# A change to a kernel

A Trainium2 kernel in raw Bass. Each change is traced through the code before it is run; then its result is given, and at the end why.

## The inputs

From the reference program:

~~~python
D_MODEL = 1024
BATCH = 1
SEQ = 1024
DEPTH = 1
PLE_DIM = 256
EXPAND = 2
D_MIX = EXPAND * D_MODEL
D_HGRN = D_MIX // 2
D_FOX = D_MIX - D_HGRN
HGRN_HEAD_DIM = 128
HGRN_HEADS = D_HGRN // HGRN_HEAD_DIM
FOX_HEAD_DIM = 64
FOX_HEADS = D_FOX // FOX_HEAD_DIM
HGRN_CHUNK = 32
FOX_BLOCK = 128
NORM_EPS = 1e-6
D_IN = 4 * D_HGRN + 4 * D_FOX + FOX_HEADS
SPLIT_POINTS = tuple(D_HGRN * j for j in range(1, 5)) + tuple(4 * D_HGRN + D_FOX * j for j in range(1, 5))
DEPTH_2 = 2
GRID_W = 64
CTX_LEN = 256
N_MIXERS = 2
HEAD_DIM = 64
N_HEADS = D_MODEL // HEAD_DIM
A_KV_HEADS = 4
A_GROUPS = N_HEADS // A_KV_HEADS
A_WINDOW = 128
A_BLOCK = 128
A_INNER = N_HEADS * HEAD_DIM
A_KV_DIM = A_KV_HEADS * HEAD_DIM
A_IN_DIM = 2 * A_INNER + 2 * A_KV_DIM
B_KH_MAX = 8
B_KW = 16
B_QW = 16
B_REG_W = 2 * B_KW
B_INNER = N_HEADS * HEAD_DIM
B_IN_DIM = 4 * B_INNER
ROPE_BASE = 10000.0
LN_EPS = 1e-5
NEG_INF = -1e30
DEEPNORM_ALPHA = (2.0 * DEPTH_2) ** 0.25
N_LAYERS_B = DEPTH_2 // 2
def setup_inputs(seed=0):
    out = dict(first_inputs(seed))
    for name, value in second_inputs(seed + 1).items():
        if name != "x":
            out[name + "_2"] = value
    return out
def setup_inputs(seed=0):
    import zlib
    import numpy as np
    out = dict(_drawn_inputs(seed))
    spreads = {}
    factors = {'b_ada_2': 8.0, 'a_sink_2': 45.56, 'b_rel_bias_2': 4.457, 'ctx_2': 2.828}
    for name, (base, spread) in spreads.items():
        noise = np.random.default_rng([zlib.crc32(name.encode()), seed]).standard_normal(out[name].shape)
        drawn = base * np.exp(spread * noise) if base else spread * noise
        out[name] = __import__('jax').numpy.asarray(drawn.astype(out[name].dtype))
    for name, factor in factors.items():
        out[name] = (out[name] * factor).astype(out[name].dtype)
    return out
~~~

## The kernel

This version passes the check below. Parts that the changes do not touch are left out, as marked.

~~~python
from contextlib import ExitStack
import numpy as np
import concourse.bass as bass
from concourse import mybir
F32 = mybir.dt.float32
F32R = mybir.dt.float32r
I32 = mybir.dt.int32
ALU = mybir.AluOpType
ACT = mybir.ActivationFunctionType
AX = mybir.AxisListType.X
ds = bass.ds
P = 128
T = 1024
D = 1024
C = 256
TC = T + C
KT = D // P
CH = 512
# ... lines 19 to 24 left out
GRID_W = 64
BIG = -1e30
EPS = 1e-6
LN_EPS = 1e-5
# ... lines 29 to 35 stand in the diff
U_OUT = U_FOX + 4 * PAIRS
U_PLE = U_OUT + 2 * KT
U_GATE = U_PLE + 2
U_A = U_GATE + KT
U_A_OUT = U_A + 20
U_B = U_A_OUT + KT
U_B_OUT = U_B + 4 * PAIRS
UNITS = U_B_OUT + KT
assert UNITS % 2 == 0
def build_program(nc, a):
    ctx = ExitStack()
    def sb(name, shape, dt=F32, at=None):
        return (at or ctx).enter_context(nc.sbuf_tensor(name, shape, dt))
    def sem(name):
        return ctx.enter_context(nc.semaphore(name))
    with ctx:
        ps = ctx.enter_context(nc.psum_tensor("ps", [P, 8 * CH], F32))
        def bank(b, n=1):
            return ps[:, b * CH:(b + n) * CH]
        h_dram = nc.dram_tensor("residual", [KT, P, TC], F32).ap()
        y_dram = nc.dram_tensor("y_parts", [2, 17, P, TC], F32).ap()
        consts = sb("consts", [P, K_END])
        vecs = sb("vecs", [P, V_END])
        ident = consts[:, K_ID:K_ID + P]
# ... lines 60 to 64 left out
        ones_mean = sb("ones_mean", [P, P])
        small = sb("small", [P, 8])
# ... lines 67 to 79 left out
        std = sb("std", [P, TC // P])
        stat_var = sem("stat_var")
# ... lines 82 to 91 left out
        def token_means(pe, src, cols, b, k, n=KT):
# ... lines 93 to 96 left out
        def broadcast_means(pe, src, cols, b, start, stop):
            for c in range(0, cols, CH):
                w = min(CH, cols - c)
                mm = pe.matmul(ps[:, b * CH + c:b * CH + c + w], ones_mean[:], src[:, c:c + w], start=start, stop=stop)
            return mm
        def token_variances(dve, cols, b, junk):
            for j in range(cols // P):
                t = slice(b * CH + j * P, b * CH + (j + 1) * P)
                ins = dve.tensor_tensor_reduce(junk[:, j * P:(j + 1) * P], ps[:, t], ident, 1.0, small[:, 0:1],
                                               ALU.mult, ALU.add, std[:, j:j + 1])
            ins.then_inc(stat_var, 1)
        def standard_deviations(act, cols, b, eps):
            n = cols // P
            src = std[:, 0:n] if b is None else ps[:, b * CH:b * CH + n]
            nc.scalar.activation(std[:, 0:n], src, ACT.Sqrt, bias=eps).then_inc(stat_sd, 1)
        def load_sqrt_table(act):
            nc.scalar.activation(small[:, 7:8], small[:, 1:2], ACT.Sqrt)
        def inverse_diagonals(dve, cols, diag, norm):
            n = cols // P
            dve.wait_ge(stat_sd, norm)
            dve.reciprocal(std[:, 0:n], std[:, 0:n])
            dve.drain()
            dve.scalar_tensor_tensor(diag[:, 0:cols].rearrange("p (j t) -> p j t", t=P),
                                     ident.unsqueeze(1).broadcast_to([P, n, P]), float(D),
                                     std[:, 0:n].unsqueeze(2).broadcast_to([P, n, P]), ALU.mult, ALU.mult
                                     ).then_inc(stat_diag, 1)
        def spread_rows(pe, cols, diag, b, norm, busy=0):
# ... lines 124 to 129 left out
        def project(pe, n, slot, hi, lo, chunks, done, tiles=range(KT), first=0, start=True, stop=True, last=True,
                    ready=None, tiles_outer=False, late=None):
            pe.wait_ge(w_ready, n + 1)
            steps = [(c, i) for c in range(len(chunks)) for i in range(len(tiles))]
            if tiles_outer:
                steps.sort(key=lambda s: s[1])
            for c, i in steps:
                cols, out, waits = chunks[c]
                if i == 0:
                    for s, v in waits:
                        pe.wait_ge(s, v)
                if ready and (c == 0):
                    pe.wait_ge(*ready(i))
                if late and c == 1 and i == len(tiles) - 1:
                    pe.wait_ge(*late)
                for p, (w, u) in enumerate(((whi, hi), (whi, lo), (wlo, hi))):
                    mm = pe.matmul(out, w(slot, tiles[i]), u[:, first + i, cols],
                                   start=start and i == 0 and p == 0,
                                   stop=stop and i == len(tiles) - 1 and p == 2)
                if i == len(tiles) - 1:
                    mm.then_inc(w_used if last and c == len(chunks) - 1 else done, 1)
        def stream_loads(sp):
            for s in range(2):
                sp.dma_start(raw[:, s, :], a["w_stream"][s]).then_inc(raw_loaded[s], 16)
# ... lines 154 to 425 left out
        def hgrn_act(act, after):
# ... lines 427 to 432 left out
            for step in [s for turn in H_TURNS for s in turn]:
                what, h = step[0], step[1] if len(step) > 1 else None
                if what == "E":
                    ch = step[1]
                    n, c = ch["head"], ch["c"]
                    src, cols = bank(ch["bank"]), slice(c * CH, (c + 1) * CH)
# ... lines 439 to 443 left out
                    elif ch["kind"] == "Q":
# ... lines 445 to 447 left out
                        ins = nc.scalar.activation(q_t[:, cols], src, ACT.Copy, scale=float(P) ** -0.5)
# ... lines 449 to 520 left out
        def hgrn_dve(dve, after):
# ... lines 522 to 535 left out
            def add_state(h, lv):
                add = ps[:, 6 * CH + lv * P:6 * CH + (lv + 1) * P]
# ... lines 538 to 845 left out
            def free(self, b):
                return [(self.shifted, PAIRS * self.NA)] + self.all_copied(PAIRS) + [(self.left, PAIRS * self.NB)]
# ... lines 848 to 863 left out
        class Flow:
# ... lines 865 to 1116 left out
            def free(self, b):
                return [[(self.shifted, self.count["S"]), (self.freed, self.count["G"]), (self.left, self.count["seg"]),
                         self.user[b] if b >= self.p_bank else None][b // 2]]
# ... lines 1120 to 1258 left out
            def dve(self, dve, steps, start, masks, evacuate, load):
                for step in steps:
                    if step[0] == "S":
# ... lines 1262 to 1268 left out
                        for i in range(len(rows[0])):
# ... lines 1270 to 1272 left out
                            for hd in range(2):
# ... lines 1274 to 1277 left out
                                ins = dve.tensor_tensor_reduce(
# ... lines 1279 to 1381 left out
        def fox_evacuate_act(act, ch):
            src, cols = fox.projected(ch), slice(ch["c0"], ch["c0"] + ch["n"])
# ... lines 1384 to 1402 left out
        def fox_evacuate_dve(dve, ch):
            src, cols = fox.projected(ch), slice(ch["c0"], ch["c0"] + ch["n"])
# ... lines 1405 to 1516 left out
        def out1_pe(pe):
            with pe.Fori(0, 2) as i:
                for r in range(2):
                    pe.wait_ge(y4_loaded[r], 16 * 16)
                    for m in range(4):
                        free = [(o_added, i * (m + 1))] + fox.free(2 * m) + fox.free(2 * m + 1)
# ... lines 1523 to 1561 left out
        def out1_dve(dve):
            dve.wait_ge(cond_set, 1)
            for what, n in OUT1_ORDER:
                if what == "pair":
                    dve.wait_ge(ada_loaded[n % 4], 16 * (n // 4 + 1))
                    for j in range(2):
                        w = ada_pair(n)[:, j, :]
                        for i, out in ((0, x_in[:, 1, :]), (1, w if n < 16 else x_in[:, 1, :])):
                            if i == 0 or n >= 16:
                                dve.drain()
                            ins = dve.tensor_tensor_reduce(out, w, cond[:, i, :], 1.0, small[:, 0:1], ALU.mult, ALU.add,
                                                           ada[:, 2 * n + j, i:i + 1])
                    ins.then_inc(ada_done, 1)
# ... lines 1575 to 1577 left out
                elif what == "low":
                    dve.wait_ge(p_hi_set, 1)
                    dve.tensor_tensor(p_lo, p_raw, p_hi.bitcast(F32), ALU.subtract).then_inc(p_lo_set, 1)
                else:
# ... lines 1582 to 1585 left out
                    dve.tensor_tensor(h_sb[:, n, :], bank(2 * m, 2), x_in[:, 0, :], ALU.add).then_inc(o_added, 1)
            dve.drain()
            modulation(dve, 1)
        def ple_pe(pe):
            pe.wait_ge(p_lo_set, 1)
            for half in range(2):
                for m in range(4):
                    j = 4 * half + m
                    free = [(ple_done, j - 1)] if j >= 2 else [(o_added, 5 + j)]
                    project(pe, U_PLE + half, half, p_hi, p_lo, two_chunks(2 * (m % 2), free), ple_chunk,
                            tiles=(2 * m, 2 * m + 1), last=m == 3)
        def gate_pe(pe):
            pe.wait_ge(ple_done, KT)
            with pe.Fori(0, KT // 2) as i:
                for m in range(2):
                    free = [(g_sig, i * 2 + (m - 1))] if m else [(g_sig, i * 2)]
                    project(pe, i * 2 + (U_GATE + m), m, r_hi, r_lo, two_chunks(2 * m, free), g_chunk,
                            ready=lambda k: (h_lo_set, k + 1))
        def ple_act(act):
            act.wait_ge(w_used, U_OUT + 12)
            for k in range(KT):
                act.wait_ge(o_added, k + 1)
                nc.scalar.copy(r_hi[:, k, :], h_sb[:, k, :]).then_inc(h_hi_set, 1)
            for m in range(KT):
                act.wait_ge(ple_chunk, 2 * (m + 1) - (m + 1) // 4)
                act.wait_ge(w_used, U_PLE + (m + 1) // 4)
                nc.scalar.copy(ple[:, m, :], bank(2 * (m % 2), 2)).then_inc(ple_done, 1)
            act.wait_ge(ada_done, PAIRS_ADA)
            act.dma_start(ctx_in[:], a["ctx_t"]).then_inc(ctx_loaded, 16)
            with act.Fori(0, KT // 2) as i:
                for m in range(2):
# ... lines 1617 to 1621 left out
                    nc.scalar.activation(sq4[:], h_sb[:, ds(i * 2 + m, 1), :].rearrange("p a t -> p (a t)"),
                                         ACT.Square).then_inc(n4_sq, 1)
        def ple_dve(dve):
            for k in range(KT):
# ... lines 1626 to 1628 left out
                dve.tensor_tensor(r_lo[:, k, :], h_sb[:, k, :], r_hi[:, k, :].bitcast(F32),
                                  ALU.subtract).then_inc(h_lo_set, 1)
            dve.wait_ge(ple_done, KT)
            dve.memset(acc4[:], 0.0)
            with dve.Fori(0, KT // 2) as i:
                for m in range(2):
# ... lines 1635 to 1638 left out
                    dve.tensor_tensor(row(h_sb), row(h_sb), sig[:, 0, :], ALU.add).then_inc(g_added, 1)
                    dve.wait_ge(n4_sq, i * 2 + (m + 1))
                    dve.tensor_tensor(acc4[:], acc4[:], sq4[:], ALU.add).then_inc(n4_acc, 1)
# ... lines 1642 to 1653 left out
        def store_h3(act):
            for k in range(KT):
                act.wait_ge(n4_h, k + 1)
                act.dma_start(h_dram[k, :, 0:T], h_sb[:, k, :]).then_inc(h_stored, 16)
            act.wait_ge(ctx_loaded, 16)
            act.dma_start(h_dram[:, :, T:TC].rearrange("k p t -> p k t"), ctx_in[:]).then_inc(h_stored, 16)
# ... lines 1660 to 1668 left out
        def scale_h3(dve):
            for k in range(KT):
                dve.scalar_tensor_tensor(h_sb[:, k, :], h_sb[:, k, :], vecs[:, V_FINAL + k:V_FINAL + k + 1],
                                         bank(6, 2), ALU.mult, ALU.mult).then_inc(n4_h, 1)
        class Layer:
            def __init__(self, l, name, n_out, cols, first=None, by_parts=False):
                self.by_parts = by_parts
                self.l, self.name, self.n_out, self.cols, self.base = l, name, n_out, cols, l * KT
                self.chunks = [(0, CH), (CH, CH), (T, C)][:3 if cols == TC else 2]
                area = ctx.enter_context(ExitStack())
                self.yh = sb(f"{name}_out_yh", [P, KT, cols], F32R, area)
                self.yl = sb(f"{name}_out_yl", [P, KT, cols], F32R, area)
                self.acc = sb(f"{name}_acc", [P, cols], at=area)
                self.res = sb(f"{name}_res", [P, 2, cols], at=area)
                sb(f"{name}_gate", [P, 2, 3], at=area)
                self.tmp = sb(f"{name}_tmp", [P, 1, cols], at=area)
                self.cond = sb(f"{name}_cond", [P, D], at=area)
# ... lines 1686 to 1708 stand in the diff
                         {0: list(waits), T: list(ctx_waits)}.get(t, [])) for t, n in self.chunks]
            def flat(self, b):
                return ps[:, b * CH:b * CH + self.cols]
            def load_parts(self, sp, mixer):
                sp.wait_ge(w_used, self.n_out)
                def load(k, cols, done):
                    for part, dst in ((0, self.yh), (1, self.yl)):
                        sp.dma_start(dst[:, k, cols].bitcast(F32), y_dram[part, k, :, cols]).then_inc(done, 16)
                sp.wait_ge(mixer.spilled, 32 * (mixer.turns0 + KT - 1))
                for k in range(KT - 1):
                    load(k, slice(0, self.cols), self.y_first)
                if self.by_parts:
                    sp.wait_ge(mixer.spilled_early, 32 * (mixer.early0 + len(mixer.early)))
                    for cols in mixer.early:
                        load(KT - 1, cols, self.y_early)
                sp.wait_ge(mixer.spilled, 32 * (mixer.turns0 + KT))
                load(KT - 1, mixer.late if self.by_parts else slice(0, self.cols), self.y_last)
            def pe(self, pe, mixer):
                last = (self.y_last, 32 * (self.l + 1))
# ... lines 1728 to 1753 stand in the diff
                def residual(i):
                    for m in range(2):
                        act.wait_ge(self.added, i * 2 + self.base)
                        act.dma_start(self.res[:, m, :], h_dram[i * 2 + m, :, 0:self.cols]).then_inc(self.res_loaded, 16)
# ... lines 1758 to 1763 left out
                    act.dma_start(self.rows[:], rows_dram).then_inc(rows_loaded, 16)
                if self.l == 0:
                    act.dma_start(self.cond[:], a["cond"][0:1, :].broadcast_to([P, D])).then_inc(cond_loaded, 16)
# ... lines 1767 to 1793 stand in the diff
                    if step == 0:
                        dve.wait_ge(cond_set, 2)
                    dve.wait_ge(ada_loaded[step // 2], 16 * (PAIRS_ADA // 4 + 1))
                    for j in range(2):
                        w = self.ada_w[:, 2 * (step % 2) + j, :]
                        dve.drain()
                        ins = dve.tensor_tensor_reduce(self.ada_x[:], w, self.cond[:], 1.0, small[:, 0:1], ALU.mult,
                                                       ALU.add, ada[:, 40 + 2 * step + j, 0:1])
                    ins.then_inc(ada_done, 1)
                    if step == 3:
# ... lines 1804 to 1811 stand in the diff
                    dve.wait_ge(self.res_loaded, 32 * i + (16 * self.base + 32))
                    if l == 1:
                        dve.wait_ge(rows_loaded, 16)
                        dve.scalar_tensor_tensor(self.res[:, m, :], self.res[:, m, :], vecs[:, V_LNG + k:V_LNG + k + 1],
                                                 self.rows[:], ALU.mult, ALU.mult)
                    parts = [slice(t, t + n) for t, n in self.chunks] if k == KT - 1 else [slice(0, self.cols)]
                    for part, cols in enumerate(parts):
                        last = part == len(parts) - 1
# ... lines 1820 to 1822 left out
                        chunks = (len(self.chunks) - 1) * k + min(part + 1, len(self.chunks) - 1) if len(parts) > 1 \
                            else (len(self.chunks) - 1) * (k + 1)
                        dve.wait_ge(self.chunk, chunks + 2 * self.base)
                        if last:
                            dve.wait_ge(w_used, self.n_out + k + 1)
                        for c, src in spans:
                            if c.start < T:
                                ins = dve.tensor_scalar(self.tmp[:, 0, c], src, gate[:, 0:1], gate[:, 2:3],
                                                        ALU.mult, ALU.add)
                            else:
                                ins = dve.tensor_scalar(self.tmp[:, 0, c], src, gate[:, 1:2], None, ALU.mult)
                        if last:
                            ins.then_inc(self.gated, 1)
                        dve.drain()
                        ins = dve.scalar_tensor_tensor(self.h[:, k, cols], self.res[:, m, cols], ALPHA,
# ... lines 1838 to 1859 stand in the diff
        class Modulated:
            def __init__(self, l, name, u, source, rows, first=None):
                self.l, self.u, self.source, self.rows = l, u, source, rows
                self.area = ctx.enter_context(ExitStack())
                self.hi = sb(f"{name}_u_hi", [P, KT, TC], F32R, self.area)
                self.lo = sb(f"{name}_u_lo", [P, KT, TC], F32R, self.area)
                self.base = l * 2 * KT
# ... lines 1867 to 1872 left out
            def ready(self, k):
# ... lines 1874 to 1878 left out
            def act(self, act, i):
                for k in range(KT):
                    s = i * KT + k
                    act.wait_ge(self.made, self.base + s + 1)
                    n = (T, C)[i]
                    nc.scalar.activation(self.hi[:, k, self.part(i)], self.u[:, s % 2, 0:n], ACT.Identity,
                                         bias=mod_shift[:, self.l, k, i:i + 1]).then_inc(self.hi_set, 1)
            def dve(self, dve, i):
                n = (T, C)[i]
                def low(k):
                    s = i * KT + k
                    dve.wait_ge(self.hi_set, self.base + s + 1)
                    dve.scalar_tensor_tensor(self.lo[:, k, self.part(i)], self.u[:, s % 2, 0:n],
                                             mod_shift[:, self.l, k, i:i + 1], self.hi[:, k, self.part(i)].bitcast(F32),
                                             ALU.add, ALU.subtract).then_inc(self.lo_set, 1)
                for k in range(KT):
# ... lines 1895 to 1897 left out
                    if rows is None:
                        ins = dve.tensor_scalar(u, self.source(k, i), g, None, ALU.mult)
                    else:
                        ins = dve.scalar_tensor_tensor(u, self.source(k, i), g, rows, ALU.mult, ALU.mult)
                    ins.then_inc(self.made, 1)
# ... lines 1903 to 1907 left out
        def window_block(b):
# ... lines 1909 to 1914 left out
            runs.append((CH, T, C))
            chunks = [(c * P, P, lo + c) for c in range(hi - lo)] + [(n + c * P, P, 8 + c) for c in range(2)]
            return {"b": b, "width": n + C + 1, "first": CH - n, "runs": runs, "chunks": chunks, "lat": n}
        ph6 = ctx.enter_context(ExitStack())
        rope = sb("rope", [P, 2, T], at=ph6)
# ... lines 1920 to 1925 stand in the diff
                       3 * P + C + 1, TC, TC, ph6)
        ph6.close()
        wa_vt = wa_v[:].rearrange("p j t -> p (j t)")
        wa_shuf = wa.silu[:, 0:T]
        a_loaded = sem("a_loaded")
# ... lines 1931 to 1938 left out
        def wa_chunks(pe, j, parts, waits=(), ready=None):
# ... lines 1940 to 1944 left out
            for k in range(KT):
                if ready:
                    pe.wait_ge(*ready(k))
                for i, c, b in parts:
                    t, n = layer_a.chunks[c]
                    for p, (w, u) in enumerate(((whi, mod_a.hi), (whi, mod_a.lo), (wlo, mod_a.hi))):
                        mm = pe.matmul(ps[:, b * CH + t:b * CH + t + n], w(i % 2, k), u[:, k, t:t + n],
                                       start=k == 0 and p == 0, stop=k == KT - 1 and p == 2)
                        if k == KT - 1 and p == 2:
                            mm.then_inc(w_used if c == 2 else wa.chunk, 1)
                        yield mm
        def wa_pe(pe):
# ... lines 1957 to 1963 left out
            for j in range(2):
# ... lines 1965 to 1976 left out
                for g in range(4):
# ... lines 1978 to 1984 left out
                    wa.pe(pe, it, [wa_k2a[g // 2]] * 2, [wa_k2b[g // 2]] * 2, [(wa_v, rows_of(g // 2))] * 2,
                          {("S", 0): [(a_lo, j * 5 + (g + 2))],
                           ("S", 1): [(a_g, it + 1)]}, nxt)
# ... lines 1988 to 1993 stand in the diff
                def copied(i, b, scale=1.0, to=wa.y[:]):
                    act.wait_ge(wa.chunk, j * 20 + 2 * (i + 1))
                    act.wait_ge(w_used, j * 10 + (U_A + i + 1))
                    return nc.scalar.activation(to, layer_a.flat(b), ACT.Copy, scale=scale
# ... lines 1998 to 2003 left out
                for kk in range(2):
                    for half in range(2):
                        ins = nc.scalar.copy(wa_k2a[kk][rows_of(half), :], wa.y[rows_of(kk), :])
                ins.then_inc(a_hi, 1)
                act.wait_ge(a_vt, j + 1)
                nc.scalar.copy(wa_v[:], ps[:, 3 * CH:3 * CH + TC].rearrange("p (j t) -> p j t", t=P)).then_inc(a_vc, 1)
                act.wait_ge(a_lo, j * 5 + 1)
                for g in range(4):
# ... lines 2012 to 2016 left out
                    for hd in range(2):
                        ins = nc.scalar.copy(wa.q2[hd][rows_of(hd), :], wa.y[rows_of(hd), :])
                    ins.then_inc(a_hi, 1)
                    for c, (t, n) in enumerate(layer_a.chunks):
                        if c < 2:
                            act.wait_ge(wa.chunk, j * 20 + (2 * (3 + 2 * g) + c + 1))
                        else:
                            act.wait_ge(w_used, j * 10 + (U_A + 4 + 2 * g))
                        ins = nc.scalar.activation(wa.silu[:, t:t + n], ps[:, 3 * CH + t:3 * CH + t + n], ACT.Silu)
                    ins.then_inc(a_g, 1)
# ... lines 2027 to 2033 stand in the diff
                def rotate(i, n, it):
                    dve.drain()
                    dve.wait_ge(wa.turned, it * wa.NG)
# ... lines 2037 to 2040 left out
                    dve.tensor_tensor(wa.y[:, 0:T], wa.y[:, 0:T], rope[:, 0, :], ALU.mult)
                    dve.tensor_tensor(wa_shuf, wa_shuf, rope[:, 1, :], ALU.mult)
                    dve.drain()
                    dve.tensor_tensor(wa.y[:, 0:T], wa.y[:, 0:T], wa_shuf, ALU.add).then_inc(a_turned, 1)
                rotate(1, j * 8, j * 4)
                dve.wait_ge(a_hi, j * 5 + 1)
                for kk in range(2):
                    r = rows_of(kk)
                    for half in range(2):
                        ins = dve.tensor_tensor(wa_k2b[kk][rows_of(half), :], wa.y[r, :],
                                                wa_k2a[kk][r, :].bitcast(F32), ALU.subtract)
                ins.then_inc(a_lo, 1)
                for g in range(4):
# ... lines 2054 to 2056 left out
                    for hd in range(2):
                        r = rows_of(hd)
                        ins = dve.tensor_tensor(wa.q2[hd][rows_of(1 - hd), :], wa.y[r, :],
                                                wa.q2[hd][r, :].bitcast(F32), ALU.subtract)
                    ins.then_inc(a_lo, 1)
                    dve.drain()
                    def masks(u):
# ... lines 2064 to 2070 stand in the diff
                    dve.wait_ge(h_stored, 16 * (KT + 1))
                    wa.dve(dve, it, lambda nm: dve.tensor_copy(nm, head_sink[:].unsqueeze(1).broadcast_to([P, 10, 2])),
                           masks)
                    wa.finish_dve(dve, it)
        mod_a.area.close()
        layer_a = Layer(0, "la", U_A_OUT, TC)
        mod_b = Modulated(1, "nb", layer_a.u, lambda k, i: layer_a.h[:, k, T:TC] if i else layer_a.h[:, k, 0:T],
                          lambda i: ps[:, T:TC] if i else ps[:, 0:T], mod_a)
# ... lines 2079 to 2097 left out
        layer_b = Layer(1, "lb", U_B_OUT, T, layer_a, by_parts=True)
# ... lines 2099 to 2119 left out
        def nb_act(act):
            def evacuate(act, ch):
                src, cols = nb.projected(ch), slice(ch["c0"], ch["c0"] + ch["n"])
                if ch["kind"] == "Q":
                    act.wait_ge(nb.scored, ch["scored"])
                    nc.scalar.activation(nb.q_hi[:, cols], src, ACT.Copy, scale=HD ** -0.5).then_inc(nb.high_out, 1)
                elif ch["kind"] == "K":
                    act.wait_ge(nb.scored, ch["scored"])
                    nc.scalar.copy(nb.k_hi[0][:, cols], src).then_inc(nb.high_out, 1)
                elif ch["kind"] == "V":
                    nc.scalar.copy(nb.vt[:, cols], src).then_inc(nb.act_out, 1)
                else:
                    nc.scalar.copy(nb.silu[:, cols], src).then_inc(nb.act_out, 1)
# ... lines 2133 to 2161 left out
        def nb_dve(dve):
            def evacuate(dve, ch):
                src, cols = nb.projected(ch), slice(ch["c0"], ch["c0"] + ch["n"])
                if ch["kind"] == "Q":
                    dve.wait_ge(nb.high_out, ch["out"][1])
                    dve.scalar_tensor_tensor(nb.q_lo[:, cols], src, HD ** -0.5, nb.q_hi[:, cols].bitcast(F32),
                                             ALU.mult, ALU.subtract).then_inc(nb.dve_out, 1)
                elif ch["kind"] == "K":
                    dve.wait_ge(nb.high_out, ch["out"][1])
                    dve.tensor_tensor(nb.k_lo[0][:, cols], src, nb.k_hi[0][:, cols].bitcast(F32),
                                      ALU.subtract).then_inc(nb.dve_out, 1)
            def masks(it, s, hd):
                if s["blk"]["mid"]:
                    return [(0, CH, nb_mid[:, hd, 0:CH])] if s["piece"] == 0 else [(CH, P + C, nb_mid[:, hd, CH:])]
                c0 = (s["blk"]["first_row"] + 6) * GRID_W
                return [(0, CH, nb_bias[:, hd, c0:c0 + CH])] if s["piece"] == 0 else [(CH, C, nb_mid[:, hd, NEAR_W:])]
            nb.dve(dve, nb.lead, None, masks, evacuate, nb_tables)
            dve.wait_ge(b_stored, 16 * KT)
            for steps in nb.turns:
                nb.dve(dve, steps, lambda it, hd: nb_top[:], masks, evacuate, nb_tables)
        b_stored = sem("b_stored")
        rows_saved = sem("rows_saved")
# ... lines 2184 to 2189 stand in the diff
            nc.scalar.copy(layer_a.rows, ps[:, 0:T]).then_inc(rows_saved, 1)
            act.drain()
            act.dma_start(rows_dram, layer_a.rows).then_inc(rows_stored, 16)
        def store_b(act):
# ... lines 2194 to 2203 stand in the diff
            for i in range(4):
                sp.dma_start(x_sb[:, 2 * i:2 * i + 2, :], a["x_t"][:, 2 * i:2 * i + 2, :]).then_inc(x_loaded[i], 16)
            stream_loads(sp)
            sp.dma_start(vecs[:], a["vecs"]).then_inc(loaded, 16)
            sp.dma_start(consts[:], a["consts"]).then_inc(loaded, 16)
            stream_loads_to(sp, 2, U_OUT + 2)
            load_hgrn_parts(sp)
            stream_loads_to(sp, U_OUT + 2, U_A_OUT + 2)
            layer_a.load_parts(sp, wa)
# ... lines 2213 to 2218 stand in the diff
        @block.scalar
        def _(act):
            norm1_act(act)
            hgrn_act(act, fox_lead_act)
# ... lines 2223 to 2273 left out
    cols = w[:, c0:c0 + width]
    if cols.shape[1] < width:
        cols = np.concatenate([cols, np.zeros((w.shape[0], width - cols.shape[1]), w.dtype)], 1)
    return cols.reshape(-1, P, width).transpose(1, 0, 2).reshape(P, -1)
def lay_out(x, p, norm_w, w_in, fox_fb, hgrn_gn, hgrn_lb_logits, w_out, w_ple, w_ple_gate, final_norm_w,
# ... lines 2279 to 2309 left out
    levels = np.concatenate(levels + [np.eye(P, dtype=bool)], 1)
    consts = np.zeros((P, K_END), np.float32)
    consts[:, K_ID:K_ID + P] = np.eye(P)
    masks = np.zeros((P, 2, T), np.float32)
# ... lines 2314 to 2320 stand in the diff
    first = np.clip(qc - 8, 0, GRID_W - 16)
    consts[:, K_COL:K_COL + GRID_W] = np.where((kc[None] >= first[:, None]) & (kc[None] < first[:, None] + 16), 0.0, BIG)
    consts[:, K_ROW + 8] = np.where(second == 0, BIG, 0.0)
    consts[:, K_ROW] = np.where(second == 1, BIG, 0.0)
    consts[:, K_ROW + 9] = BIG
    rows = np.arange(-6, 8)[None, :, None] - second[:, None, None] + 7
    rel_bias = b_rel_bias_2[0][:, rows, np.clip(kc[None, None] - qc[:, None, None] + 15, 0, 30)].reshape(16, P, -1)
    t = np.arange(T)
# ... lines 2329 to 2331 left out
    for part in range(4):
        ang = angles[part % 2]
        for b, sign in ((0, -1.0), (1, 1.0)):
            r = slice(32 * part + 16 * b, 32 * part + 16 * b + 16)
            rope[r, 0] = np.cos(ang)
            rope[r, 1] = sign * np.sin(ang)
    vecs = np.concatenate([_tiles(norm_w[0]), _tiles(hgrn_gn[0]), _tiles(final_norm_w),
                           _tiles(ln_g_2.reshape(-1)), _tiles(ln_b_2.reshape(-1)), _tiles(b_ada_2.reshape(-1)),
                           _tiles(hgrn_lb_logits[0])], 1)
    lay = lambda v: np.ascontiguousarray(v)
    return {
# ... lines 2343 to 2348 stand in the diff
        "w_ada": lay(w_ada_2.reshape(2, D, 24, P).transpose(0, 2, 3, 1).reshape(ADA_UNITS, P, D)),
        "p_t": lay(p[0, 0].T.reshape(2, P, T).transpose(1, 0, 2)),
        "ctx_t": lay(ctx_2[0].T.reshape(KT, P, C).transpose(1, 0, 2)),
# ... lines 2352 to 2367 left out
~~~

## The check

Each version is built for the chip and then run in the instruction-level simulator with its race detector on. The run must end, and the outputs must be finite and agree with the reference within bounds. A version can fail by a data race, a semaphore race, a deadlock, NaN or inf, wrong values, a read of memory that it has not written, or a refusal by the build. The simulator fills memory that was never written with NaN and refuses most reads of bytes that still belong to an earlier tile. The race detector takes semaphore waits and drains, with what follows from them, as order. Queue order serves between TensorE's matmuls and transposes, except in the row-tile case below; on another engine it does not order a compute instruction's write after an earlier compute instruction's read, whatever the distance. It also counts as data races, when nothing orders them, two engines on one PSUM bank and 32-partition quadrant, reads included; two matmuls from different row tiles of one tiling mode into one bank and quadrant; and two Pool instructions in which different Q7 cores both read or both write the same 16 partitions, the cores being counted from each operand's start partition. A wait on an engine's compute instruction covers its earlier compute instructions. Most reads of SBUF or PSUM bytes last written under another tensor's name are refused, padding included.

## Change 1, to the kernel above

~~~diff
--- before.py
+++ after.py
@@ -29,7 +29,8 @@
 ALPHA = (2.0 * 2) ** 0.25
 ADA_UNITS = 48
 V_NORM, V_GN, V_FINAL, V_LNG, V_LNB, V_BADA, V_LB, V_END = 0, 8, 16, 24, 40, 56, 104, 112
-K_ID, K_TRI, K_WIN, K_COL, K_ROW, K_END = 0, 128, 256, 256 + 640, 256 + 640 + 64, 256 + 640 + 64 + 10
+K_ID, K_TRI, K_COL, K_ROW, K_END = 0, 128, 256, 256 + 64, 256 + 64 + 10
+WIN = 3 * P + 256
 U_HGRN = 0
 U_FZ = U_HGRN + 4 * HG
 U_FOX = U_FZ + 2
@@ -1686,23 +1687,32 @@
                 self.ada_w = sb(f"{name}_ada_w", [P, 4, D], at=area)
                 self.ada_x = sb(f"{name}_ada_x", [P, D], at=area)
                 self.rows = sb(f"{name}_rows", [P, T], at=area) if l else self.ada_w[:, 3, :]
-                sb(f"{name}_gap", [P, 2 * 256], at=area)
-                self.u = sb(f"{name}_u", [P, 2, T], at=area)
+                if l:
+                    sb(f"{name}_gap", [P, 2 * 256], at=area)
+                self.t2 = sb(f"{name}_t2", [P, 2, cols], at=area)
+                self.u = self.t2[:, :, 0:T]
                 self.h = sb(f"{name}_h", [P, KT, cols], at=area)
+                self.acc2 = sb(f"{name}_acc2", [P, cols], at=area)
+                self.c_ctx = sb(f"{name}_c_ctx", [P, C], at=area)
+                self.c_tok = sb(f"{name}_c_tok", [P, cols // P], at=area)
+                self.d_tok = sb(f"{name}_d_tok", [P, cols // P], at=area)
                 area.close()
                 area = ctx.enter_context(ExitStack())
-                self.sq = sb(f"{name}_sq", [P, 2, cols], at=area)
                 self.diag = sb(f"{name}_diag", [P, cols], at=area)
                 area.close()
                 for what in () if first else ("y_first", "y_early", "y_last", "res_loaded", "chunk", "gated", "added", "summed",
-                                              "mean_sum", "centred", "sq_set", "sq_sum", "normed"):
+                                              "mean_sum", "centred", "early_mean", "early_copied", "early_set",
+                                              "early_sq", "last_summed", "squared", "token_sum", "normed"):
                     self.sems[what] = sem(f"layer_{what}")
                 s = self.sems
                 self.y_first, self.y_early, self.y_last = s["y_first"], s["y_early"], s["y_last"]
                 self.res_loaded = s["res_loaded"]
                 self.chunk, self.gated, self.added, self.summed = s["chunk"], s["gated"], s["added"], s["summed"]
-                self.mean_sum, self.centred, self.sq_set = s["mean_sum"], s["centred"], s["sq_set"]
-                self.sq_sum, self.normed = s["sq_sum"], s["normed"]
+                self.mean_sum, self.centred, self.normed = s["mean_sum"], s["centred"], s["normed"]
+                self.early_mean, self.early_copied = s["early_mean"], s["early_copied"]
+                self.early_set, self.early_sq = s["early_set"], s["early_sq"]
+                self.last_summed, self.squared, self.token_sum = s["last_summed"], s["squared"], s["token_sum"]
+                self.early0, self.parts0 = (KT - 1 + 3, 3) if l else (0, 0)
             sems = {}
             def span(self, b, waits=(), ctx_waits=()):
                 return [(slice(t, t + n), ps[:, b * CH + t:b * CH + t + n],
@@ -1728,26 +1738,39 @@
                 def ready(k):
                     return (self.y_first, 32 * (KT - 1) * (self.l + 1)) if k < KT - 1 else (
                         (self.y_early, 32 * len(mixer.early)) if self.by_parts else last)
-                with pe.Fori(0, KT // 2) as i:
-                    for m in range(2):
-                        free = [w for b in (range(3) if m == 0 else range(3, 8)) for w in mixer.free(b)]
-                        project(pe, i * 2 + (self.n_out + m), m, self.yh, self.yl,
-                                self.span(3 * m, free + [(self.gated, i * 2 + (self.base + m))]), self.chunk,
-                                ready=ready, tiles_outer=m == 0 and not self.by_parts,
-                                late=last if self.by_parts else None)
-                pe.wait_ge(self.summed, (KT - 1) * (self.l + 1))
+                for k in range(KT):
+                    m = k % 2
+                    free = [w for b in (range(3) if m == 0 else range(3, 8)) for w in mixer.free(b)]
+                    project(pe, self.n_out + k, m, self.yh, self.yl,
+                            self.span(3 * m, free + [(self.gated, self.base + k)]), self.chunk,
+                            ready=ready, tiles_outer=m == 0 and not self.by_parts,
+                            late=last if self.by_parts else None)
+                    if k == 2:
+                        pe.wait_ge(self.added, self.base + 1)
+                        if self.cols == TC:
+                            broadcast_means(pe, self.h[:, 0, T:TC], C, 6, True, True).then_inc(self.early_mean, 1)
+                    if k == 3:
+                        pe.wait_ge(self.early_copied, 1)
+                        broadcast_means(pe, self.h[:, 0, 0:T], T, 6, True, True).then_inc(self.early_mean, 1)
                 pe.wait_ge(self.gated, 1 + self.base + KT - 1)
-                broadcast_means(pe, self.acc, self.cols, 0, True, False)
-                pe.wait_ge(self.added, self.base + KT)
-                broadcast_means(pe, self.h[:, KT - 1, :], self.cols, 0, False, True).then_inc(self.mean_sum, 1)
-                pe.wait_ge(self.gated, 1 + self.base + KT)
-                for k in range(KT):
-                    pe.wait_ge(self.sq_set, self.base + k + 1)
-                    broadcast_means(pe, self.sq[:, k % 2, :], self.cols, 3, k == 0, k == KT - 1
-                                    ).then_inc(self.sq_sum, 1)
+                parts = self.chunks
+                for p, (t, n) in enumerate(parts):
+                    pe.wait_ge(self.last_summed, self.parts0 + p + 1)
+                    self.token_sums(pe, self.acc, t, n, 0)
+                    if p == len(parts) - 1:
+                        pe.wait_ge(self.gated, 1 + self.base + KT)
+                        broadcast_means(pe, self.acc, self.cols, 3, True, True).then_inc(self.mean_sum, 1)
+                    pe.wait_ge(self.squared, self.parts0 + p + 1)
+                    mm = self.token_sums(pe, self.acc2, t, n, 1)
+                mm.then_inc(self.token_sum, 1)
                 spread_rows(pe, self.cols, self.diag, 0, 3 + self.l, 18)
                 if self.l == 0:
                     keep_busy(pe, 6, 10)
+            def token_sums(self, pe, src, t, n, b):
+                for j in range(t // P, (t + n) // P):
+                    mm = pe.matmul(ps[:, b * CH + j:b * CH + j + 1], src[:, j * P:(j + 1) * P], ones_mean[:, 0:1],
+                                   start=True, stop=True)
+                return mm
             def act(self, act, mixer):
                 for s, v in mixer.quiet():
                     act.wait_ge(s, v)
@@ -1767,27 +1790,37 @@
                     next_ada(0)
                     act.wait_ge(cond_loaded, 48)
                     nc.scalar.activation(self.cond[:], self.cond[:], ACT.Silu).then_inc(cond_set, 1)
+                def squares(j, cols=slice(0, self.cols), n=0):
+                    act.wait_ge(self.early_set, self.early0 + j + n + 1)
+                    buf = self.t2[:, j % 2, cols]
+                    nc.scalar.activation(buf, buf, ACT.Square).then_inc(self.early_sq, 1)
                 residual(1)
                 if self.l == 0:
+                    act.wait_ge(self.early_mean, 1)
+                    nc.scalar.copy(self.c_ctx[:], ps[:, 6 * CH:6 * CH + C]).then_inc(self.early_copied, 1)
                     next_ada(1)
                 residual(2)
+                for j in range(5):
+                    squares(j)
                 residual(3)
+                squares(5)
                 if self.l == 0:
                     act.wait_ge(ada_done, PAIRS_ADA + 4)
                     load_bias(act, 0)
-                for k in range(KT):
-                    act.wait_ge(self.centred, self.base + k + 1)
-                    if k >= 2:
-                        act.wait_ge(self.sq_sum, self.base + k - 1)
-                    nc.scalar.activation(self.sq[:, k % 2, :], self.h[:, k, :], ACT.Square).then_inc(self.sq_set, 1)
-                    if self.l == 0:
-                        act.dma_start(h_dram[k, :, 0:T], self.h[:, k, 0:T]).then_inc(b_stored, 16)
+                squares(6)
+                for p, (t, n) in enumerate(self.chunks):
+                    squares(KT - 1, slice(t, t + n), p)
                 load_sqrt_table(act)
                 act.wait_ge(stat_var, 2 + self.l)
                 standard_deviations(act, self.cols, None, small[:, 2:3])
+                if self.l == 0:
+                    for k in range(KT):
+                        act.wait_ge(self.centred, self.base + k + 1)
+                        act.dma_start(h_dram[k, :, 0:T], self.h[:, k, 0:T]).then_inc(b_stored, 16)
             def dve(self, dve, meanwhile=None):
                 l = self.l
                 dve.memset(self.acc[:], 0.0)
+                dve.memset(self.acc2[:], 0.0)
                 if l == 0:
                     dve.drain().then_inc(self.gated, 1)
                 def dot_gates(step):
@@ -1804,8 +1837,32 @@
                         dve.drain()
                         dve.tensor_tensor(gates[:, 1, :, 0], ada[:, 40:48, 0], vecs[:, V_BADA + 40:V_BADA + 48], ALU.add)
                         dve.drain()
+                def from_centre(j, cols=slice(0, self.cols)):
+                    dve.drain()
+                    buf = self.t2[:, j % 2, :]
+                    lat = slice(cols.start, min(cols.stop, T))
+                    if lat.stop > lat.start:
+                        ins = dve.scalar_tensor_tensor(buf[:, lat], ps[:, 6 * CH + lat.start:6 * CH + lat.stop], -8.0,
+                                                       self.h[:, j, lat], ALU.mult, ALU.add)
+                    if cols.stop > T:
+                        ins = dve.scalar_tensor_tensor(buf[:, T:TC], self.c_ctx[:], -8.0, self.h[:, j, T:TC],
+                                                       ALU.mult, ALU.add)
+                    ins.then_inc(self.early_set, 1)
+                def add_square(j, cols=slice(0, self.cols), n=0):
+                    dve.wait_ge(self.early_sq, self.early0 + j + n + 1)
+                    dve.drain()
+                    return dve.tensor_tensor(self.acc2[:, cols], self.acc2[:, cols], self.t2[:, j % 2, cols], ALU.add)
+                def centre_tokens():
+                    dve.wait_ge(self.early_mean, 2 + l)
+                    for j in range(self.cols // P):
+                        src = ps[:, 6 * CH + j * P:6 * CH + (j + 1) * P] if j < T // P else \
+                            self.c_ctx[:, j * P - T:(j + 1) * P - T]
+                        dve.tensor_tensor_reduce(self.t2[:, 1, j * P:(j + 1) * P], src, ident, 8.0, small[:, 0:1],
+                                                 ALU.mult, ALU.add, self.c_tok[:, j:j + 1])
                 for k in range(KT):
                     i, m = k // 2, k % 2
+                    if k == KT - 1:
+                        add_square(KT - 2)
                     gate = gates[:, l, k, :]
                     if l == 0 and k in (2, 3, 5, 6):
                         dot_gates((2, 3, 5, 6).index(k))
@@ -1838,22 +1895,63 @@
                                                        self.tmp[:, 0, cols], ALU.mult, ALU.add)
                         if last:
                             ins.then_inc(self.added, 1)
+                        if k == KT - 1:
+                            dve.drain()
+                            dve.tensor_tensor(self.acc[:, cols], self.acc[:, cols], self.h[:, k, cols], ALU.add
+                                              ).then_inc(self.last_summed, 1)
+                            from_centre(k, cols)
+                            if part == 0:
+                                add_square(k, cols).then_inc(self.squared, 1)
                     if k < KT - 1:
                         dve.drain()
                         dve.tensor_tensor(self.acc[:], self.acc[:], self.h[:, k, :], ALU.add).then_inc(self.summed, 1)
+                    if k == 3:
+                        centre_tokens()
+                        from_centre(0)
+                        from_centre(1)
+                        add_square(0)
+                        add_square(1)
+                    elif k == 4:
+                        from_centre(2)
+                        from_centre(3)
+                        add_square(2)
+                        from_centre(4)
+                        add_square(3)
+                        add_square(4)
+                    elif k == 5:
+                        from_centre(5)
+                        add_square(5)
+                    elif k == 6:
+                        from_centre(6)
+                for p, (t, n) in list(enumerate(self.chunks))[1:]:
+                    add_square(KT - 1, slice(t, t + n), p).then_inc(self.squared, 1)
                 dve.drain()
                 dve.wait_ge(self.mean_sum, l + 1)
-                for k in range(KT):
-                    dve.tensor_tensor(self.h[:, k, :], self.h[:, k, :], self.flat(0), ALU.subtract
-                                      ).then_inc(self.centred, 1)
+                for k in range(2):
+                    self.centre(dve, k)
+                n = self.cols // P
+                dve.wait_ge(self.token_sum, l + 1)
+                dve.tensor_tensor(self.d_tok[:], ps[:, 0:n], self.c_tok[:], ALU.subtract)
+                dve.drain()
+                dve.tensor_tensor(self.d_tok[:], self.d_tok[:], self.d_tok[:], ALU.mult)
+                dve.drain()
+                dve.tensor_tensor(std[:, 0:n], ps[:, CH:CH + n], self.d_tok[:], ALU.subtract).then_inc(stat_var, 1)
+                self.centre(dve, 2)
+                inverse_diagonals(dve, self.cols, self.diag, 3 + l)
+                for k in range(3, KT if l == 0 else 5):
+                    self.centre(dve, k)
                 if meanwhile:
                     meanwhile(dve)
-                dve.wait_ge(self.sq_sum, self.base + KT)
-                token_variances(dve, self.cols, 3, self.diag)
-                inverse_diagonals(dve, self.cols, self.diag, 3 + l)
+                dve.drain()
                 dve.wait_ge(stat_row, 3 + l)
+            def centre(self, dve, k):
+                dve.tensor_tensor(self.h[:, k, :], self.h[:, k, :], self.flat(3), ALU.subtract
+                                  ).then_inc(self.centred, 1)
             def scale(self, dve):
                 for k in range(KT):
+                    if k >= 5:
+                        self.centre(dve, k)
+                        dve.drain()
                     dve.scalar_tensor_tensor(self.h[:, k, 0:T], self.h[:, k, 0:T],
                                              vecs[:, V_LNG + 8 * self.l + k:V_LNG + 8 * self.l + k + 1],
                                              ps[:, 0:T], ALU.mult, ALU.mult).then_inc(self.normed, 1)
@@ -1920,6 +2018,7 @@
         wa_k2a = [sb(f"wa_k2a{i}", [P, TC], F32R, ph6) for i in range(2)]
         wa_k2b = [sb(f"wa_k2b{i}", [P, TC], F32R, ph6) for i in range(2)]
         wa_v = sb("wa_v", [P, 10, P], at=ph6)
+        wa_win = sb("wa_win", [P, WIN], at=ph6)
         nsink = sb("nsink", [P, 16], at=ph6)
         head_sink = sb("head_sink", [P, 2], at=ph6)
         wa = Attention("wa", [window_block(b) for b in range(10)], [[0, 1, 2, 3], [4, 5, 6, 7], [8, 9]],
@@ -1988,6 +2087,7 @@
                     run(nxt)
         def load_tables(act):
             act.dma_start(rope[:], a["rope"]).then_inc(a_loaded, 16)
+            act.dma_start(wa_win[:], a["win"]).then_inc(a_loaded, 16)
             act.dma_start(nsink[:], a["a_sink"].broadcast_to([P, 16])).then_inc(a_loaded, 16)
         def wa_act(act):
             for j in range(2):
@@ -2027,7 +2127,7 @@
                     wa.act(act, it)
                     wa.finish_act(act, it, it, TC)
         def wa_dve(dve):
-            dve.wait_ge(a_loaded, 32)
+            dve.wait_ge(a_loaded, 48)
             dve.tensor_scalar(nsink[:], nsink[:], -1.0, None, ALU.mult)
             dve.drain().then_inc(a_set, 1)
             with dve.Fori(0, 2) as j:
@@ -2064,7 +2164,7 @@
                         blk = wa.blocks[u // 2]
                         b, n, w = blk["b"], blk["lat"], blk["width"]
                         dve.tensor_copy(wa.l[:, u % 3, w - 1:w], head_sink[:, u % 2:u % 2 + 1])
-                        win = consts[:, K_WIN:K_WIN + 3 * P + C]
+                        win = wa_win
                         if b == 7:
                             return [(0, n, win[:, 0:n]), (n, C, win[:, 3 * P:])]
                         return [(0, n + C, win[:, 3 * P - n:])]
@@ -2184,6 +2284,7 @@
         rows_stored = sem("rows_stored")
         rows_loaded = sem("rows_loaded")
         rows_dram = nc.dram_tensor("inverse_rows", [P, T], F32).ap()
+        out_set = sem("out_set")
         out_stored = sem("out_stored")
         def store_rows(act):
             act.wait_ge(mod_b.made, mod_b.base + KT)
@@ -2194,10 +2295,12 @@
             for k in range(KT):
                 act.wait_ge(layer_b.normed, k + 1)
                 nc.scalar.activation(layer_b.h[:, k, :], layer_b.h[:, k, :], ACT.Identity,
-                                     bias=vecs[:, V_LNB + KT + k:V_LNB + KT + k + 1])
-                act.drain()
-                act.dma_start(a["out"][k], layer_b.h[:, k, :]).then_inc(out_stored, 16)
-            act.wait_ge(out_stored, 16 * KT)
+                                     bias=vecs[:, V_LNB + KT + k:V_LNB + KT + k + 1]).then_inc(out_set, 1)
+        def send_b(sp):
+            for k in range(KT):
+                sp.wait_ge(out_set, k + 1)
+                sp.dma_start(a["out"][k], layer_b.h[:, k, :]).then_inc(out_stored, 16)
+            sp.wait_ge(out_stored, 16 * KT)
         block = ctx.enter_context(nc.Block())
         @block.sync
         def _(sp):
@@ -2213,6 +2316,7 @@
             stream_loads_to(sp, U_A_OUT + 2, U_B_OUT + 2)
             layer_b.load_parts(sp, nb)
             stream_loads_to(sp, U_B_OUT + 2, UNITS)
+            send_b(sp)
         @block.gpsimd
         def _(pool):
             stream_splits(pool)
@@ -2314,7 +2418,7 @@
     masks[:, 0, :levels.shape[1]] = levels
     masks[:, 1] = (np.arange(T) % HGRN_CHUNK != 0)
     consts[:, K_TRI:K_TRI + P] = np.where(s[None] > s[:, None], BIG, 0.0)
-    win = consts[:, K_WIN:K_WIN + 640]
+    win = np.zeros((P, WIN), np.float32)
     win[:, 0:P] = np.where(s[None] < s[:, None], BIG, 0.0)
     win[:, 2 * P:3 * P] = np.where(s[None] > s[:, None], BIG, 0.0)
     qc, kc, second = s % GRID_W, np.arange(GRID_W), s // GRID_W
@@ -2343,6 +2447,7 @@
         "w_stream": lay(np.stack(units)),
         "vecs": lay(vecs),
         "consts": consts,
+        "win": win,
         "hgrn_masks": masks,
         "fox_fb": lay(fox_fb[0][:, None]),
         "cond": lay(np.concatenate([c_2, c_ctx_2[None]])),
~~~

### Trace

1. Hunks in order.
 - Constants: `K_WIN` goes, `consts` shrinks by 640 floats (2560 B), `WIN` = 640.
 - `Layer.__init__`: `t2` replaces gap and `u` in layer a; `acc2`, `c_ctx`, `c_tok`, `d_tok` are new; `sq` goes; eight semaphores replace or join the old ones.
 - `Layer.pe`: `Fori` becomes a Python loop; early means go to banks 6-7, token sums to banks 0 and 1, the mean to bank 3.
 - `Layer.act`: squares from `t2`; the store of `h` moves after the square root.
 - `Layer.dve`: shifted variance through `from_centre`, `add_square`, `centre_tokens`.
 - `scale`: centres k = 5..7.
 - `wa_win`: new SBUF table, `a_loaded` 48, new input `win`.
 - Output: `send_b` on the sync queue, semaphore `out_set`.

2. Projection loop. The old wait was `i * 2 + (self.base + m)`, the new one `self.base + k`: the same number. Weight units stay `n_out + k`, slot k % 2. At k=0 the wait is `gated` ≥ 0, at k=3 ≥ 3 (the initial drain plus tiles 0 and 1), at k=7 ≥ 7. Closed.

3. Early means, layer 0. After project k=2, PE waits `added` ≥ 1 and writes 256 columns of bank 6; `early_mean` becomes 1. ACT copies them to `c_ctx` and sets `early_copied`. At k=3 PE waits for that copy before rewriting bank 6, then `early_mean` becomes 2. Layer 1 makes only the second broadcast, giving 3, and DVE waits `2 + l`. Did anyone else own banks 6-7? At k=1 the waits include `mixer.free(b)` for b in 3..7. `c_ctx` reaches DVE through ACT, PE and `early_mean`. Closed.

4. Can the square pipeline deadlock? `from_centre(0)` and `(1)` follow k=3. ACT is then past `residual(2)`, which needs `added` ≥ 4; tile 3 gave that before `centre_tokens`. ACT squares 0 and 1, so `add_square` waits 1 and 2 are met. At k=4 come tiles 2, 3, 4, all before `residual(3)`; tile 5 uses the second half of residual pair 2, already issued. After tile 5, `added` is 6, so `residual(3)` goes and `squares(5)` follows. At k=7 DVE waits `early_sq` ≥ 7; ACT first needs the four gate sums, the last made at k=6. The ACT waits visible before it are met; `load_bias` is left out. No visible cycle.

5. Counts. Tiles 0..6 give 7 increments of `early_set`; the last tile's three parts give 8, 9, 10. `early0` for layer 1 is `KT - 1 + 3` = 10. `last_summed` and `squared` end at 3, equal to `parts0`. Layer 1's two parts then need 4 and 5. `gated` ends layer 0 at 9; layer 1 asks 16 and 17. Closed.

6. Buffer reuse in `t2`. `from_centre(4)` overwrites slot 0 after `add_square(2)`, `from_centre(5)` slot 1 after `add_square(3)`, `from_centre(6)` slot 0 after `add_square(4)`, tile 7 slot 1 after `add_square(5)`. Each `from_centre` begins with `dve.drain()`, so earlier DVE reads finish; ACT's square was awaited by `add_square`. The junk of `centre_tokens` in slot 1 is likewise drained. Closed.

7. PSUM at the end. Token sums start after `gated` shows tile 6 read, so banks 0-2 are free. The mean uses bank 3 after `gated` shows tile 7 read; layer a spans 3..5, since 1536 + 1280 < 3072. Repeated `start=True` in bank 0 clears bits, but the Trainium skill's PSUM page says unwritten bytes keep their data, so the columns survive. DVE reads them after `token_sum`. The real `spread_rows` output waits for the diagonals, which follow those DVE reads. Where its `busy=18` filler matmuls write is left out; banks 0 and 1 are now read by DVE during that interval. This remains a risk, not a finding.

8. Arithmetic. `ones_mean` carries 1/1024, since `inverse_diagonals` multiplies by `float(D)`. Eight times the broadcast of tile 0 is that tile's channel mean c. `t2` = h - c; `acc2` gives E[(h-c)²]; `c_tok` picks c by the identity; subtracting (mean - c)² gives the variance. Operands: each DVE instruction takes one PSUM tensor. Values agree.

9. Are tiles centred twice? `dve` centres 0..7 for l=0 and 0..4 for l=1; `scale` adds 5..7. Its gain rows `V_LNG + 8 * self.l` suit layer b, while layer a's gain is applied through `self.res`. The call itself is left out. In layer b, the drain in `scale` separates centring from multiplying; the drain before `stat_row` covers 0..4.

10. Standard deviation and stores. `stat_var` still gets one increment per layer. ACT finishes the square root before waiting on `centred`, so `inverse_diagonals` cannot block on the store. All eight centres occur in layer 0, so all eight stores issue and `b_stored` reaches 128. Residual reads of `h_dram` were awaited through `res_loaded` before.

11. Memory overlay. `diag` now starts at the old `yh` start. It is written after `token_sum`, a later PE result than any `yh` read; `mod_b.hi` is made after `stat_row`. In layer a the old gap plus `u` was 2048 + 8192 = 10240 B, and `t2` is 10240 B, so `h` does not move. `u` becomes a strided view. Whether `load_bias` targets the former gap is left out.

12. New early write: `dve.memset(self.acc2[:], 0.0)` comes right after the mixer, without a wait of its own. From the layer's base, layer a's `acc2` begins at 178208 B and layer b's at 153632 B. The mixer tensors there are left out. Bytes still read by ACT, PE or a spill DMA would make a race; DVE's own final waits may already cover them. This is the least supported access, and the printed lines do not show an overlap with a live reader.

13. Space. Layer a now reaches 184456 B above its base. `consts` returns 2560 B, the new tail costs 6248 B. The permanent tensors are partly left out, so the total cannot be formed. Against about 208 KiB it is not comfortable.

14. `wa_win` is written by its own DMA, and DVE waits 3 × 16 = 48 before the first use. Its 640 columns match `3 * P + C`, and numpy zeros fill the context part. The attention tensors keep their absolute start: consts lose 2560 B, `wa_win` adds 2560 B.

15. Output: ACT increments `out_set` per activation; sync waits k + 1, sends, then waits 128. All stream loads precede it and do not need it. Closed.

16. Forecast: no printed line breaks an order, count or value. The riskiest new accesses are the `acc2` memset and the reads of banks 0 and 1 beside the filler matmuls. For the latter, `dve.wait_ge(self.token_sum, l + 1)` closes the producer side, while the filler is unseen. A pass is expected, with a data race as the first alternative.

Verdict before the run: it passes the check (chance of passing: 66 in 100).

### Result

The version passed the check. It also gave the right result on a Trainium2 chip.

## Why change 1 passed

A near version failed with a data race:

~~~text
RaceCondition: Single-core race (core 0)
READ(lb_h) without proper synchronization with prior op WRITE(lb_h) which is DVE instruction #3870, but this READ is only synchronized with DVE instructions through #3869.
Prior Instruction I-29959 : DVE TensorTensor out=[dt.float32@lb_h_set+3072:[[8192, 128], [1, 1024]]] in=[dt.float32@lb_h_set+3072:[[8192, 128], [1, 1024]], dt.float32@ps_set+1536:[[4096, 128], [1, 1024]]] op=AluOpType.subtract  update:S[layer_centred]++1
[cut]
~~~

From that version to this one (the hunks that bear on the fault; 4 others are left out):

~~~diff
--- before.py
+++ after.py
@@ -1940,13 +1937,20 @@
                 dve.drain()
                 dve.tensor_tensor(std[:, 0:n], ps[:, CH:CH + n], self.d_tok[:], ALU.subtract).then_inc(stat_var, 1)
-                centre(2)
+                self.centre(dve, 2)
                 inverse_diagonals(dve, self.cols, self.diag, 3 + l)
-                for k in range(3, KT):
-                    centre(k)
+                for k in range(3, KT if l == 0 else 5):
+                    self.centre(dve, k)
                 if meanwhile:
                     meanwhile(dve)
+                dve.drain()
                 dve.wait_ge(stat_row, 3 + l)
+            def centre(self, dve, k):
+                dve.tensor_tensor(self.h[:, k, :], self.h[:, k, :], self.flat(3), ALU.subtract
+                                  ).then_inc(self.centred, 1)
             def scale(self, dve):
                 for k in range(KT):
+                    if k >= 5:
+                        self.centre(dve, k)
+                        dve.drain()
                     dve.scalar_tensor_tensor(self.h[:, k, 0:T], self.h[:, k, 0:T],
                                              vecs[:, V_LNG + 8 * self.l + k:V_LNG + 8 * self.l + k + 1],
~~~

The weakest place is `Layer.scale`, which reads each `self.h[:, k, ...]` that `centre` has just written on the same engine. In this version `dve.drain()` stands before `dve.wait_ge(stat_row, 3 + l)` and covers layer b's tiles 0 to 4. Tiles 5 to 7 are centred inside `scale`, each followed by its own `dve.drain()`.

The near version centred 3 to 7 after `inverse_diagonals` and had neither drain. Its message names a DVE subtract at `lb_h_set+3072`, reading `ps_set+1536`. These are 3 × 1024 and 3 × 512 elements, so it is `centre(3)`, incrementing `layer_centred`. The read is ordered only through #3869, one instruction earlier. Likely #3869 is the last instruction of `inverse_diagonals`, which increments `stat_diag`; DVE's wait on `stat_row` then covers it but not #3870. The message does not print the reader; likely it is the `scale` product of tile 3.

The rule is the check's: waits and drains give order, and DVE queue order does not make this read safe. The Trainium skill's VectorE page also says that a same-engine read-after-write without a semaphore can read stale data on trn2. This version also passed on a chip; no chip run of the near version is shown.

The trace in hindsight. Step 9 decided it: "the drain in `scale` separates centring from multiplying; the drain before `stat_row` covers 0..4", which is the order the near version lacked. Step 16 nevertheless named other accesses as riskiest.

One false count, in step 1: "eight semaphores replace or join the old ones"; the `Layer` list gains seven (`early_mean`, `early_copied`, `early_set`, `early_sq`, `last_summed`, `squared`, `token_sum`) and loses two.

Steps 7, 9, 11, 12 and 13 rested partly on left-out lines: the filler matmuls, the call of `scale`, `load_bias`, the mixer's tensors and the space total. The passing check settles for the simulator that the `acc2` memset and the bank reads raise no reported race, and that the build finds space.

To carry over. When in-place DVE writes are moved after the instruction whose semaphore a later wait depends on, check that a drain or later wait covers every moved write before the same engine reads it.
